# A change to a kernel

A Trainium2 kernel in Tile. Each change is traced through the code before it is run; then its result is given, and at the end why.

## The inputs

From the reference program:

~~~python
D_MODEL = 1024
BATCH = 1
SEQ = 512
DEPTH = 2
HEAD_DIM = 64
H_FOX = 8
H_SB = 8
N_HEADS = H_FOX + H_SB
MIX_WIDTH = N_HEADS * HEAD_DIM
ATTN_IN = 3 * MIX_WIDTH + H_FOX
CONV_WIDTH = D_MODEL
CONV_K = 3
FFN_CONV_K = 3
D_FF = 2816
Q_BLOCK = 128
N_ATTN = (DEPTH + 1) // 2
N_CONV = DEPTH // 2
EPS = 1e-6
kernel_name = 'fox_stickbreak_shortconv_hybrid'
_drawn_inputs = setup_inputs
def setup_inputs(seed: int = 0) -> dict:
    key = jax.random.key(seed)
    ks = jax.random.split(key, 20)
    f32 = jnp.float32
    out_scale = (2 * DEPTH) ** -0.5
    def normal(k, shape, scale):
        return scale * jax.random.normal(k, shape, f32)
    def gain(k, shape):
        return 1.0 + 0.05 * jax.random.normal(k, shape, f32)
    x = jax.random.normal(ks[0], (BATCH, SEQ, D_MODEL), f32)
    attn_norm = gain(ks[1], (N_ATTN, D_MODEL))
    attn_w_in = normal(ks[2], (N_ATTN, D_MODEL, ATTN_IN), D_MODEL ** -0.5)
    attn_f_bias = jnp.linspace(1.0, 6.0, H_FOX, dtype=f32)[None, :] + normal(ks[3], (N_ATTN, H_FOX), 0.1)
    fox_q_gain = gain(ks[4], (N_ATTN, HEAD_DIM))
    fox_k_gain = gain(ks[5], (N_ATTN, HEAD_DIM))
    sb_q_gain = gain(ks[6], (N_ATTN, HEAD_DIM))
    sb_k_gain = gain(ks[7], (N_ATTN, HEAD_DIM))
    attn_w_out = normal(ks[8], (N_ATTN, MIX_WIDTH, D_MODEL), out_scale * MIX_WIDTH ** -0.5)
    conv_norm = gain(ks[9], (N_CONV, D_MODEL))
    conv_w_in = normal(ks[10], (N_CONV, D_MODEL, 3 * CONV_WIDTH), D_MODEL ** -0.5)
    conv_kernel = normal(ks[11], (N_CONV, CONV_K, CONV_WIDTH), CONV_K ** -0.5)
    conv_w_out = normal(ks[12], (N_CONV, CONV_WIDTH, D_MODEL), out_scale * CONV_WIDTH ** -0.5)
    ffn_norm = gain(ks[13], (DEPTH, D_MODEL))
    ffn_w_up = normal(ks[14], (DEPTH, D_MODEL, 2 * D_FF), D_MODEL ** -0.5)
    ffn_conv = normal(ks[15], (DEPTH, FFN_CONV_K, 2 * D_FF), FFN_CONV_K ** -0.5)
    ffn_w_down = normal(ks[16], (DEPTH, D_FF, D_MODEL), out_scale * D_FF ** -0.5)
    return {
        'x': x,
        'attn_norm': attn_norm, 'attn_w_in': attn_w_in, 'attn_f_bias': attn_f_bias,
        'fox_q_gain': fox_q_gain, 'fox_k_gain': fox_k_gain,
        'sb_q_gain': sb_q_gain, 'sb_k_gain': sb_k_gain, 'attn_w_out': attn_w_out,
        'conv_norm': conv_norm, 'conv_w_in': conv_w_in, 'conv_kernel': conv_kernel,
        'conv_w_out': conv_w_out,
        'ffn_norm': ffn_norm, 'ffn_w_up': ffn_w_up, 'ffn_conv': ffn_conv, 'ffn_w_down': ffn_w_down,
    }
def setup_inputs(seed=0):
    import zlib
    import numpy as np
    out = dict(_drawn_inputs(seed))
    spreads = {}
    factors = {'attn_norm': 2.715,
     'fox_q_gain': 8.0,
     'fox_k_gain': 8.0,
     'sb_q_gain': 7.914,
     'sb_k_gain': 8.0,
     'ffn_norm': 2.938,
     'conv_norm': 3.864}
    for name, (base, spread) in spreads.items():
        noise = np.random.default_rng([zlib.crc32(name.encode()), seed]).standard_normal(out[name].shape)
        drawn = base * np.exp(spread * noise) if base else spread * noise
        out[name] = __import__('jax').numpy.asarray(drawn.astype(out[name].dtype))
    for name, factor in factors.items():
        out[name] = (out[name] * factor).astype(out[name].dtype)
    return out
~~~

## The kernel

This version passes the check below.

~~~python
from contextlib import ExitStack
import concourse.bass as bass
import concourse.tile as tile
from concourse import mybir
from concourse._compat import with_exitstack
from concourse.masks import make_identity
F32 = mybir.dt.float32
F32R = mybir.dt.float32r
BF16 = mybir.dt.bfloat16
I32 = mybir.dt.int32
AF = mybir.ActivationFunctionType
ALU = mybir.AluOpType
AX = mybir.AxisListType
P = 128
S = 512
NB = S // P
D = 1024
ND = D // P
DFF = 2816
NF = DFF // P
HD = 64
EPS = 1e-6
MASKED = -1.0e30
CHUNK = 1056
AHEAD = 2
PT = 2
WB = 4
PRE = 12.0
SUM_STEP = 0.6
WARM = 34
HEADS, NORM0 = 4.0, 4.6
SUMS, ROWS = 3.0, 5.0
NSUMS, NROWS = 4.0, 3.0
FILL1, FILL2 = 1.0, 2.6
@with_exitstack
def trunk(
    ctx: ExitStack,
    tc: tile.TileContext,
    x, attn_norm, attn_w_in, attn_f_bias, fox_q_gain, fox_k_gain, sb_q_gain, sb_k_gain,
    attn_w_out, conv_norm, conv_w_in, conv_kernel, conv_w_out, ffn_norm, ffn_w_up,
    ffn_conv, ffn_w_down, out,
):
    nc = tc.nc
    act, dve, pe, pool = nc.scalar, nc.vector, nc.tensor, nc.gpsimd
    const = ctx.enter_context(tc.tile_pool(name="const", bufs=1))
    wp = ctx.enter_context(tc.tile_pool(name="wp", bufs=3))
    work = ctx.enter_context(tc.tile_pool(name="work", bufs=2))
    tiny = ctx.enter_context(tc.tile_pool(name="tiny", bufs=4))
    ps = ctx.enter_context(tc.tile_pool(name="ps", bufs=3, space=bass.MemoryType.PSUM))
    n_ps = [0]
    def bank(tag):
        n_ps[0] += 1
        return ps.tile([P, S], F32, tag=tag, name=f"ps{tag}{n_ps[0]}", bufs={"a": 2, "b": 4, "c": 2}[tag])
    def f32(ap):
        return ap.bitcast(F32)
    blank = tiny.tile([P, P], BF16, tag="blank", name="blank", bufs=1)
    nc.vector.memset(blank, 0.0)
    xin_scope = ExitStack()
    xin = xin_scope.enter_context(tc.tile_pool(name="xin", bufs=1))
    x_tok = xin.tile([P, NB, D], F32, tag="x", name="x_tok")
    xr = x[0].rearrange("(b p) d -> p b d", p=P)
    first = xin.tile([8, P], F32, tag="first", name="first")
    act.dma_start(first, attn_norm[0].rearrange("(t p) -> t p", p=P))
    heads_in = xin.tile([4, P], F32, tag="heads_in", name="heads_in")
    def load_heads():
        for i, g in enumerate((fox_q_gain, fox_k_gain, sb_q_gain, sb_k_gain)):
            nc.gpsimd.dma_start(heads_in[i:i + 1, :].rearrange("o (j d) -> o j d", j=2), g[:, None, :].to_broadcast([1, 2, HD]))
    def load_x(q):
        nc.sync.dma_start(x_tok[:, :, q * 256:(q + 1) * 256], xr[:, :, q * 256:(q + 1) * 256])
    load_x(0)
    warm = tiny.tile([P, 1], F32, tag="warm", name="warm", bufs=1)
    act.activation(warm, blank[:, 0:1], AF.Copy)
    spare = wp.tile([P, CHUNK], F32, tag="raw", name="spare")
    small = spare[0:48, 0:P]
    f_bias = const.tile([P, 8], F32, tag="f_bias", name="f_bias")
    taps_in = spare[0:66, 512:1024].rearrange("p (i c) -> p i c", c=P)
    def load_small():
        q = nc.gpsimd
        q.dma_start(f_bias, attn_f_bias.to_broadcast([P, 8]))
        q.dma_start(small[0:16, :], ffn_norm.rearrange("l (t p) -> (l t) p", p=P))
        q.dma_start(small[16:24, :], conv_norm[0].rearrange("(t p) -> t p", p=P))
        q.dma_start(small[24:48, :], conv_kernel[0].rearrange("j (t p) -> (j t) p", p=P))
        for layer in range(2):
            rows = ffn_conv[layer].rearrange("j (t p) -> (j t) p", p=P)
            for half in range(2):
                q.dma_start(taps_in[:, 2 * layer + half, :], rows[66 * half:66 * (half + 1), :])
    ident = const.tile([P, P], F32, tag="ident", name="ident")
    make_identity(nc, ident)
    ident16 = const.tile([P, P], BF16, tag="ident16", name="ident16")
    make_identity(nc, ident16)
    masks = []
    for i in range(2):
        m = const.tile([P, P], BF16, tag=f"mask{i}", name=f"mask{i}")
        pool.memset(m, 0.0)
        pool.affine_select(out=m, in_=m, pattern=[[-1, P]], compare_op=ALU.is_ge, fill=MASKED, base=-i, channel_multiplier=1)
        masks.append(m)
    head_ones = const.tile([P, 2], F32, tag="head_ones", name="head_ones")
    pool.memset(head_ones, 0.0)
    pool.memset(head_ones[0:HD, 0:1], 1.0)
    pool.memset(head_ones[HD:P, 1:2], 1.0)
    ones = const.tile([P, 1], F32, tag="ones", name="ones")
    pool.memset(ones, 1.0)
    gains = const.tile([P, 48], F32, tag="gains", name="gains")
    taps = const.tile([P, 4 * 66], F32, tag="taps", name="taps")
    first_gains = const.tile([P, 8], F32, tag="first_gains", name="first_gains")
    head_gains = const.tile([P, 4], F32, tag="head_gains", name="head_gains")
    def load_gains():
        t = bank("c")
        pe.transpose(t[:, 0:48], small, ident[0:48, 0:48])
        dve.tensor_copy(gains, t[:, 0:48])
        t = bank("c")
        for i in range(4):
            pe.transpose(t[:, i * 66:(i + 1) * 66], taps_in[:, i, :], ident[0:66, 0:66])
        dve.tensor_copy(taps, t[:, 0:4 * 66])
    def load_head_gains():
        t = bank("c")
        pe.transpose(t[:, 0:4], heads_in, ident[0:4, 0:4])
        dve.tensor_copy(head_gains, t[:, 0:4])
        for i in (0, 2):
            dve.tensor_scalar(head_gains[:, i:i + 1], head_gains[:, i:i + 1], HD ** -0.5, None, op0=ALU.mult)
    def gain_of(norm, f):
        return gains[:, norm + f:norm + f + 1]
    def ffn_tap(layer, j, t):
        i = (layer * 3 + j) * 44 + t
        return taps[:, i:i + 1]
    def conv_tap(j, t):
        i = 24 + j * 8 + t
        return gains[:, i:i + 1]
    def behind(later, earlier):
        tc.add_manual_dep(
            later.ins, earlier.ins.name,
            mybir.DependencyInfo(mybir.DependencyClass.NoSync, mybir.DependencyReason.DATA), reason="order",
        )
    clock, later, fillers, quota = [0.0], [], [], [0.0]
    def spend(us):
        clock[0] += us
        while later and later[0][0] <= clock[0]:
            later.pop(0)[2]()
    def after(us, fn):
        later.append((clock[0] + us, len(later), fn))
        later.sort(key=lambda e: e[0])
    def flush():
        while later:
            later.pop(0)[2]()
    def fill(us):
        quota[0] += us
        while quota[0] > 0 and fillers:
            before = clock[0]
            if next(fillers[0], None) is None:
                fillers.pop(0)
            quota[0] -= clock[0] - before
    def run(gen):
        for _ in gen:
            pass
    wanted, ready, at, halve = [], [], [0], {}
    def want(dram, k0, nk, c0, n, *more):
        wanted.append((dram, k0, nk, (c0, n) + more))
    def load(i):
        dram, k0, nk, parts = wanted[i]
        n = sum(parts[1::2])
        raw = wp.tile([P, CHUNK], F32, tag="raw", name=f"raw{i}")
        hi = wp.tile([P, CHUNK], F32R, tag="whi", name=f"whi{i}", bufs=3)
        lo = wp.tile([P, CHUNK], F32R, tag="wlo", name=f"wlo{i}", bufs=3)
        v = raw[:, 0:nk * n].rearrange("p (k c) -> p k c", c=n)
        to = 0
        for c0, width in zip(parts[::2], parts[1::2]):
            with nc.allow_non_contiguous_dma(reason="eight columns"):
                nc.sync.dma_start(
                    v[:, :, to:to + width], dram[k0 * P:(k0 + nk) * P, c0:c0 + width].rearrange("(k p) c -> p k c", p=P))
            to += width
        def part(a, b):
            at_ = slice(a * n, b * n)
            made = act.activation(hi[:, at_], raw[:, at_], AF.Copy)
            dve.tensor_tensor(lo[:, at_], raw[:, at_], f32(hi[:, at_]), op=ALU.subtract)
            return made
        halve[i] = part, nk
        return [t[:, 0:nk * n].rearrange("p (k c) -> p k c", c=n) for t in (hi, lo)]
    def split_all(i, last=None):
        part, nk = halve.pop(i)
        made = part(0, nk)
        if last is not None:
            behind(made, last)
    def weights(ahead=AHEAD):
        while len(ready) < min(len(wanted), at[0] + 1 + ahead):
            ready.append(load(len(ready)))
            split_all(len(ready) - 1)
        at[0] += 1
        return ready[at[0] - 1]
    def mm3(acc, w, rhs, first, last):
        pe.matmul(acc, w[0], rhs[0], start=first, stop=False)
        pe.matmul(acc, w[0], rhs[1], start=False, stop=False)
        pe.matmul(acc, w[1], rhs[0], start=False, stop=last)
        spend(0.65)
    h = const.tile([P, ND, S], F32, tag="h", name="h")
    hs_hi = const.tile([P, ND, S], F32R, tag="hs_hi", name="hs_hi")
    hs_lo = const.tile([P, ND, S], F32R, tag="hs_lo", name="hs_lo")
    class Norm:
        def __init__(self, name, base):
            self.name, self.base = name, base
            self.row, self.held = None, []
            self.acc = work.tile([P, S], F32, tag="y", name=f"nacc_{name}") if name != "n0" else None
        def feed(self, f, src):
            g = gain_of(self.base, f)
            act.activation(hs_hi[:, f, :], src, AF.Copy, scale=g)
            dve.scalar_tensor_tensor(hs_lo[:, f, :], src, g, f32(hs_hi[:, f, :]), op0=ALU.mult, op1=ALU.subtract)
            if f == 0:
                act.activation(self.acc, src, AF.Square)
            else:
                sq = work.tile([P, S], F32, tag="sq", name=f"sq_{self.name}{f}")
                act.activation(sq, src, AF.Square)
                dve.tensor_tensor(self.acc, self.acc, sq, op=ALU.add)
        def scale(self, sums):
            v = tiny.tile([P, NB], F32, tag="nv", name=f"nv_{self.name}")
            dve.tensor_scalar(v, sums, 1.0 / D, EPS, op0=ALU.mult, op1=ALU.add)
            self.col = const.tile([P, NB], F32, tag="ncol", name=f"ncol_{self.name}", bufs=2)
            rsqrt(self.col, v, NB, self.name)
            if self.name != "n0":
                after(NROWS, self.spread)
        def spread(self):
            self.row = work.tile([P, S], F32, tag="nrow", name=f"nrow_{self.name}", bufs=1)
            t = bank("c")
            for b in range(NB):
                pe.transpose(t[:, b * P:(b + 1) * P], self.col[:, b:b + 1].to_broadcast([P, P]), ident)
            act.activation(self.row, t, AF.Copy)
            for fn in self.held:
                fn()
        def scaled(self, fn):
            if self.row is None:
                self.held.append(fn)
            else:
                fn()
        def finish(self):
            def sums(b, t):
                pe.matmul(t[:, b:b + 1], self.acc[:, b * P:(b + 1) * P], ones, start=True, stop=True)
                if b == NB - 1:
                    self.scale(t[:, 0:NB])
                else:
                    after(SUM_STEP, lambda: sums(b + 1, t))
            after(NSUMS, lambda: sums(0, bank("c")))
    def rsqrt(dst, v, n, name):
        def t(tag, dt=F32):
            return tiny.tile([P, n], dt, tag=f"{tag}{n}", name=f"{tag}_{name}")
        half = t("rh")
        dve.tensor_scalar(half, v, -0.5, None, op0=ALU.mult)
        shifted = t("rs", I32)
        dve.tensor_scalar(shifted, v.bitcast(I32), 1, None, op0=ALU.logical_shift_right)
        guess = t("rg", I32)
        dve.tensor_scalar(guess, shifted, -1, 0x5F3759DF, op0=ALU.mult, op1=ALU.add)
        y = guess.bitcast(F32)
        for i in range(3):
            a = t("ra")
            dve.tensor_tensor(a, y, y, op=ALU.mult)
            b = t("rb")
            dve.tensor_tensor(b, a, half, op=ALU.mult)
            z = dst if i == 2 else t("ry")
            dve.scalar_tensor_tensor(z, b, 1.5, y, op0=ALU.add, op1=ALU.mult)
            y = z
    def split(hi, lo, src):
        act.activation(hi, src, AF.Copy)
        dve.tensor_tensor(lo, src, f32(hi), op=ALU.subtract)
    def causal_conv(dst, src, tap):
        act.activation(dst, src, AF.Copy, scale=tap(2))
        for j in (1, 0):
            d = 2 - j
            dve.scalar_tensor_tensor(dst[:, d:], src[:, 0:S - d], tap(j), dst[:, d:], op0=ALU.mult, op1=ALU.add)
    w_in, w_out = attn_w_in[0], attn_w_out[0]
    QKV = 3 * D
    def want_qk(p):
        want(w_in, 0, 8, D + p * P, P)
        want(w_in, 0, 8, p * P, P)
    def want_v(g):
        for k in range(0, 8, 4):
            want(w_in, k, 4, 2 * D + g * 256, 256, *((QKV, 8) if g == 0 else ()))
    def want_out(g):
        for o in range(0, ND, 2):
            want(w_out, 4 * g, 4, o * P, 256)
    want_qk(0)
    for g, ps_ in enumerate(((1, 2), (3, 4), (5, 6), (7,))):
        if g == 0:
            want_v(0)
        for p_ in ps_:
            want_qk(p_)
        if g < 3:
            want_v(g + 1)
    want_out(0)
    want_out(1)
    def want_ffn(layer):
        for j in range(NF):
            want(ffn_w_up[layer], 0, 8, j * P, P)
            want(ffn_w_up[layer], 0, 8, DFF + j * P, P)
    def want_down():
        for o in range(ND):
            for k0, nk in ((0, 8), (8, 7), (15, 7)):
                want(ffn_w_down[0], k0, nk, o * P, P)
    def want_last():
        for c in range(2):
            for k in range(0, NF, 2):
                want(ffn_w_down[1], k, 2, c * 512, 512)
    want_ffn(0)
    want_down()
    for o in range(ND):
        for part in (2, 1, 0):
            want(conv_w_in[0], 0, 8, part * D + o * P, P)
    for o in range(ND):
        want(conv_w_out[0], 0, 8, o * P, P)
    want_ffn(1)
    want_last()
    def hs(k):
        return hs_hi[:, k, :], hs_lo[:, k, :]
    def products(acc, w):
        for k in range(ND):
            mm3(acc, (w[0][:, k, :], w[1][:, k, :]), hs(k), k == 0, k == ND - 1)
            yield 1
    def project(acc, w):
        run(products(acc, w))
    def mixed(g):
        return (ap_.tile([P, 4, S], F32R, tag="o_hi", name=f"o_hi{g}", bufs=2),
                ap_.tile([P, 4, S], F32R, tag=("o_lo", "dl")[g], name=f"o_lo{g}"))
    def choose():
        one = const.tile([P, 4, 4], F32, tag="one", name="one")
        pool.memset(one, 0.0)
        for j in range(4):
            for e in range(2):
                pool.affine_select(
                    out=one[:, j, :], in_=one[:, j, :], pattern=[[-1, 4]], compare_op=ALU.not_equal,
                    fill=1.0, base=-(e * HD + 4 * j), channel_multiplier=1,
                )
        both = const.tile([P, 2, 4], F32, tag="both", name="both")
        pool.tensor_tensor(both, one[:, 0::2, :], one[:, 1::2, :], op=ALU.add)
        two = const.tile([P, 4, 2], F32, tag="two", name="two")
        pool.tensor_tensor(two, one[:, :, 0:2], one[:, :, 2:4], op=ALU.add)
        by = const.tile([P, 4], F32, tag="by", name="by")
        pool.tensor_tensor(by, two[:, :, 0], two[:, :, 1], op=ALU.add)
        cols = const.tile([P, 4], F32, tag="cols", name="cols")
        pool.tensor_tensor(cols[:, 0:2], by[:, 0:2], by[:, 2:4], op=ALU.add)
        pool.tensor_tensor(cols[:, 2:4], by[:, 0::2], by[:, 1::2], op=ALU.add)
        pool.tensor_scalar(cols[:, 3:4], cols[:, 3:4], -1.0, None, op0=ALU.mult)
        sel = {n: cols[:, i:i + 1] for i, n in enumerate(("hi", "lo", "q", "-k"))}
        for p in range(4):
            sel["q", p], sel["k", p] = (both[:, i, p:p + 1] for i in range(2))
        return sel
    gate = const.tile([P, NB, 8], F32, tag="gate", name="gate")
    def log_gate():
        m, e = (tiny.tile([P, NB, 8], F32, tag=n, name=n, bufs=1) for n in ("gm", "ge"))
        dve.scalar_tensor_tensor(e, gate, -1.0, gate, op0=ALU.mult, op1=ALU.max)
        act.activation(e, e, AF.Exp, scale=-1.0)
        act.activation(e, e, AF.Ln, bias=1.0)
        dve.tensor_scalar(m, gate, 0.0, None, op0=ALU.min)
        dve.tensor_tensor(m, m, e, op=ALU.subtract)
        wide = work.tile([P, S], F32, tag="u0", name="fwide").rearrange("p (b c) -> p b c", b=NB)
        pool.memset(wide, 0.0)
        src = m.rearrange("p b (q e) -> p b e q", e=2)
        for j in range(4):
            dve.tensor_copy(wide.rearrange("p b (e c) -> p b e c", e=2)[:, :, :, 4 * j:4 * j + 4], src)
        after(5.0, lambda: decay(wide))
    def decay(wide):
        t = bank("c")
        for b in range(NB):
            pe.transpose(t[:, b * P:(b + 1) * P], wide[:, b, :], ident)
        cum = work.tile([P, S], F32, tag="y", name="cum")
        dve.tensor_tensor_scan(cum, t, wide.rearrange("p b c -> p (b c)"), 0.0, op0=ALU.add, op1=ALU.bypass)
        hi = aw.tile([P, S], F32R, tag="qk_hi0", name="fhi")
        lo = aw.tile([P, S], F32R, tag="qk_lo0", name="flo")
        split(hi, lo, cum)
        dve.tensor_scalar(f32(lo), f32(lo), sel["lo"], None, op0=ALU.mult)
        both = work.tile([P, S], F32, tag="u0", name="fboth")
        dve.scalar_tensor_tensor(both, f32(hi), sel["hi"], f32(lo), op0=ALU.mult, op1=ALU.add)
        for p in range(4):
            dve.tensor_scalar(dl[:, p, :], both, sel["q", p], sel["k", p], op0=ALU.mult, op1=ALU.add)
        dve.tensor_scalar(dr, both, sel["-k"], sel["q"], op0=ALU.mult, op1=ALU.add)
        done.add("decay")
    v_tiles = {}
    def values(g):
        ws = [weights(), weights(AHEAD - 1)]
        v = v_tiles[g] = ap_.tile([P, NB, 4, 2, HD], F32R, tag="v", name=f"v{g}", bufs=2)
        n = 256 if g else 264
        for b in range(NB):
            acc = bank("a")
            tok = slice(b * P, (b + 1) * P)
            for k in range(ND):
                w = ws[k // 4]
                mm3_rhs(acc[:, 0:n], (hs_hi[:, k, tok], hs_lo[:, k, tok]), (w[0][:, k % 4, :], w[1][:, k % 4, :]), k == 0, k == ND - 1)
                spend(0.33)
                yield 1
            r = norm.col[:, b:b + 1]
            src = acc[:, 0:256].rearrange("p (h d) -> p h d", d=HD)
            act.activation(v[:, b, :, 0, :], src, AF.Copy, scale=r)
            dve.scalar_tensor_tensor(v[:, b, :, 1, :], src, r, f32(v[:, b, :, 0, :]), op0=ALU.mult, op1=ALU.subtract)
            if g == 0:
                dve.scalar_tensor_tensor(gate[:, b, :], acc[:, 256:264], r, f_bias, op0=ALU.mult, op1=ALU.add)
        done.add(("v", g))
    def mm3_rhs(acc, lhs, w, first, last):
        pe.matmul(acc, lhs[0], w[0], start=first, stop=False)
        pe.matmul(acc, lhs[0], w[1], start=False, stop=False)
        pe.matmul(acc, lhs[1], w[0], start=False, stop=last)
    rx2 = const.tile([P, NB], F32, tag="rx2", name="rx2")
    def square_norm():
        dve.tensor_tensor(rx2, norm.col, norm.col, op=ALU.mult)
        dve.tensor_scalar(rx2, rx2, 1.0 / HD, None, op0=ALU.mult)
    halves, q_scale, done = {}, {}, set()
    def need(what):
        while what not in done:
            assert fillers
            fill(0.5)
    def queries_keys(p):
        fox = p < 4
        v = tiny.tile([P, NB, 2, 2], F32, tag="qv", name=f"qv{p}")
        r = tiny.tile([P, NB, 2, 2], F32, tag="qr", name=f"qr{p}")
        kept, got = {}, {}
        halves[p] = got
        def pair(i):
            got[i] = [aw.tile([P, S], F32R, tag=f"qk_{n}{i}", name=f"qk_{n}{p}{i}", bufs=2) for n in ("hi", "lo")]
            return got[i]
        def sums(i, sq, b, t):
            pe.matmul(t[:, 2 * b:2 * b + 2], sq[:, b * P:(b + 1) * P], head_ones, start=True, stop=True)
            if b == NB - 1:
                dve.tensor_tensor(
                    v[:, :, i, :], t[:, 0:2 * NB].rearrange("p (b h) -> p b h", b=NB),
                    rx2[:, :, None].to_broadcast([P, NB, 2]), op=ALU.mult,
                )
                if i == 1:
                    scales()
            else:
                after(SUM_STEP, lambda: sums(i, sq, b + 1, t))
        def scales():
            vf, rf = (t.rearrange("p b i h -> p (b i h)") for t in (v, r))
            dve.tensor_scalar(vf, vf, EPS, None, op0=ALU.add)
            rsqrt(rf, vf, 16, f"qk{p}")
            rf = r.rearrange("p b i h -> p b (i h)")
            dve.tensor_tensor(rf, rf, norm.col[:, :, None].to_broadcast([P, NB, 4]), op=ALU.mult)
            if not fox:
                s = q_scale[p] = aw.tile([P, 2, NB, 2], F32, tag="qscale", name=f"qscale{p}", bufs=3)
                dve.tensor_copy(s[:, 0], r[:, :, 1, :])
                dve.tensor_scalar(s[:, 1], r[:, :, 1, :], -1.0, None, op0=ALU.mult)
            wides = {}
            for i in kept:
                wides[i] = work.tile([P, S], F32, tag="u0", name=f"qwide{p}{i}").rearrange("p (b h d) -> p b h d", b=NB, h=2)
                dve.tensor_copy(wides[i], r[:, :, i, :][:, :, :, None].to_broadcast([P, NB, 2, HD]))
            after(ROWS, lambda: rows(wides))
        def rows(wides):
            for i in kept:
                t = bank("c")
                for b in range(NB):
                    pe.transpose(t[:, b * P:(b + 1) * P], wides[i][:, b].rearrange("p h d -> p (h d)"), ident)
                n = work.tile([P, S], F32, tag="y", name=f"qn{p}{i}")
                dve.tensor_tensor(n, kept[i], t, op=ALU.mult)
                split(*pair(i), n)
            done.add(("qk", p))
        for i in range(2):
            acc = bank("a")
            yield from products(acc, weights())
            sq = work.tile([P, S], F32, tag="sq", name=f"sq_{p}{i}")
            act.activation(sq, acc, AF.Square)
            g = head_gains[:, (0 if fox else 2) + (1 - i):][:, 0:1]
            if i == 1 and not fox:
                hi, lo = pair(i)
                act.activation(hi, acc, AF.Copy, scale=g)
                dve.scalar_tensor_tensor(lo, acc, g, f32(hi), op0=ALU.mult, op1=ALU.subtract)
            else:
                kept[i] = work.tile([P, S], F32, tag="u1", name=f"qk{p}{i}", bufs=3)
                act.activation(kept[i], acc, AF.Copy, scale=g)
            after(SUMS, lambda i=i, sq=sq: sums(i, sq, 0, bank("c")))
    def logits(p, b):
        fox = p < 4
        need(("qk", p))
        need("decay")
        (k_hi, k_lo), (q_hi, q_lo) = (halves[p][i] for i in range(2))
        n = (b + 1) * P
        wide = max(n, 256)
        tok = slice(b * P, n)
        ss = [bank("b") for _ in range(2)]
        for step, (ql, kl) in enumerate(((q_hi, k_hi), (q_hi, k_lo), (q_lo, k_hi))):
            for e in range(2):
                rows = slice(e * HD, (e + 1) * HD)
                pe.matmul(ss[e][:, 0:wide], ql[rows, tok], kl[rows, 0:wide], start=step == 0, stop=False)
        if fox:
            for e in range(2):
                rows = slice(e * HD, (e + 1) * HD)
                pe.matmul(ss[e][:, 0:wide], dl[rows, p, tok], dr[rows, 0:wide], start=False, stop=False)
        for e in range(2):
            pe.matmul(ss[e][:, tok], ident16, masks[0 if fox else 1], start=False, stop=True)
        spend((4 if fox else 3) * wide * 0.00044 + 0.12)
        ws = []
        for e in range(2):
            s = ss[e]
            w = aw.tile([P, S], F32, tag="w", name=f"w{p}{b}{e}", bufs=WB)
            ws.append(w)
            if fox:
                top = tiny.tile([P, 1], F32, tag="top", name=f"top{p}{b}{e}")
                dve.reduce_max(top, s[:, 0:n], axis=AX.X, negate=True)
                total = tiny.tile([P, 1], F32, tag="total", name=f"total{p}{b}{e}")
                act.activation(w[:, 0:n], s[:, 0:n], AF.Exp, bias=top, accum_out=total)
                inv = tiny.tile([P, 1], F32, tag="inv", name=f"inv{p}{b}{e}")
                dve.reciprocal(inv, total)
                dve.tensor_scalar(w[:, 0:n], w[:, 0:n], inv, None, op0=ALU.mult)
            else:
                scale = q_scale[p]
                rest = aw.tile([P, S], F32, tag="rest", name=f"rest{p}{b}{e}")
                act.activation(rest[:, 0:n], s[:, 0:n], AF.Sigmoid, scale=scale[:, 1, b, e:e + 1])
                act.activation(w[:, 0:n], s[:, 0:n], AF.Sigmoid, scale=scale[:, 0, b, e:e + 1])
                back = rest[:, 1:n][:, ::-1]
                dve.tensor_tensor_scan(back, back, back, 1.0, op0=ALU.mult, op1=ALU.bypass)
                dve.tensor_tensor(w[:, 0:n - 1], w[:, 0:n - 1], rest[:, 1:n], op=ALU.mult)
        return ws
    pts = {}
    def turn(p, b, ws):
        half, n = b // 2, (b + 1) * P
        if b % 2 == 0:
            pts[p, half] = []
            for e in range(2):
                both = [aw.tile([P, NB, 256], F32R, tag=f"pt{i}", name=f"pt{p}{half}{e}{i}", bufs=PT) for i in range(2)]
                for t in both:
                    pool.memset(f32(t[:, 2 * half + 1, 0:P]), 0.0)
                pts[p, half].append(both)
        at_ = slice((b % 2) * P, (b % 2 + 1) * P)
        for e in range(2):
            t = bank("c")
            for k in range(b + 1):
                pe.transpose(t[:, k * P:(k + 1) * P], ws[e][:, k * P:(k + 1) * P], ident)
            src = t[:, 0:n].rearrange("p (k q) -> p k q", q=P)
            hi, lo = pts[p, half][e]
            act.activation(hi[:, 0:b + 1, at_], src, AF.Copy)
            dve.tensor_tensor(lo[:, 0:b + 1, at_], src, f32(hi[:, 0:b + 1, at_]), op=ALU.subtract)
        spend(0.22 * (b + 1))
    def weigh(p, half):
        need(("v", p // 2))
        v = v_tiles[p // 2]
        acc = bank("a")
        to = slice(half * 256, (half + 1) * 256)
        last = 2 * half + 1
        for e in range(2):
            hi, lo = pts[p, half][e]
            for k in range(last + 1):
                w = v[:, k, 2 * (p % 2) + e].rearrange("p i d -> p (i d)")
                pe.matmul(acc[:, e * 256:(e + 1) * 256], w, hi[:, k, :], start=k == 0, stop=False)
                pe.matmul(acc[:, e * 256:(e + 1) * 256], w, lo[:, k, :], start=False, stop=k == last)
        spend(0.44 * (last + 1))
        if p == 4 and half == 0:
            o_tiles[1] = mixed(1)
        o_hi, o_lo = o_tiles[p // 4]
        total = work.tile([P, S], F32, tag="y", name=f"o{p}{half}")[:, 0:256]
        for e in range(2):
            own, other = (slice(i * HD, (i + 1) * HD) for i in (e, 1 - e))
            cols = slice(e * 256, (e + 1) * 256)
            act.activation(total[own, :], acc[other, cols], AF.Copy)
            dve.tensor_tensor(total[own, :], acc[own, cols], total[own, :], op=ALU.add)
        split(o_hi[:, p % 4, to], o_lo[:, p % 4, to], total)
    def output(g, done):
        o_hi, o_lo = o_tiles[g]
        for o in range(ND):
            if o % 2 == 0:
                w = weights()
            acc = bank("a")
            c = slice((o % 2) * P, (o % 2 + 1) * P)
            for k in range(4):
                mm3(acc, (w[0][:, k, c], w[1][:, k, c]), (o_hi[:, k, :], o_lo[:, k, :]), k == 0, k == 3)
                yield 1
            done(o, acc)
    def residual(o, acc):
        dve.tensor_tensor(h[:, o, :], acc, h[:, o, :], op=ALU.add)
    t = bank("c")
    for _ in range(WARM):
        pe.matmul(t[:, 0:P], blank, blank, start=True, stop=True)
    t = bank("c")
    pe.transpose(t[:, 0:8], first, ident[0:8, 0:8])
    dve.tensor_copy(first_gains, t[:, 0:8])
    norm = Norm("n0", 0)
    sums0 = const.tile([P, NB], F32, tag="sums0", name="sums0")
    taken = {}
    def take(f):
        t = taken[f] = bank("bbbbccbb"[f])
        for b in range(NB):
            pe.transpose(t[:, b * P:(b + 1) * P], x_tok[:, b, f * P:(f + 1) * P], ident)
        g = first_gains[:, f:f + 1]
        made = act.activation(hs_hi[:, f, :], t, AF.Copy, scale=g)
        dve.scalar_tensor_tensor(hs_lo[:, f, :], t, g, f32(hs_hi[:, f, :]), op0=ALU.mult, op1=ALU.subtract)
        return made
    def keep(f):
        t = taken.pop(f)
        if f % 2:
            act.activation(h[:, f, :], t, AF.Copy)
        else:
            dve.tensor_copy(h[:, f, :], t)
    def squares(b):
        sq = xin.tile([P, D], F32, tag="sq0", name=f"sq0{b}")
        behind(act.activation(sq, x_tok[:, b, :], AF.Square, accum_out=sums0[:, b:b + 1]), last_taken)
    ready.append(load(0))
    for q in range(1, 4):
        load_x(q)
    for i in range(1, 1 + AHEAD):
        ready.append(load(i))
    load_heads()
    after(HEADS, load_head_gains)
    qk0 = queries_keys(0)
    part, nk = halve.pop(0)
    for f in range(0, ND, 2):
        for i in range(2):
            last_taken = take(f + i)
            if f == 0:
                part(i * nk // 2, (i + 1) * nk // 2)
        if f == 2:
            keep(0)
            keep(1)
        for i in range(2):
            next(qk0)
    for i in range(1, 1 + AHEAD):
        split_all(i, last_taken)
    for f in range(2, ND):
        after(0.6 * (f - 1), lambda f=f: keep(f))
    for b in range(NB):
        after(0.5 + b, lambda b=b: squares(b))
    after(NORM0, lambda: (norm.scale(sums0), square_norm()))
    for k in range(ND):
        next(qk0)
    flush()
    xin_scope.close()
    attn = ExitStack()
    ap_ = attn.enter_context(tc.tile_pool(name="attn", bufs=1))
    aw = attn.enter_context(tc.tile_pool(name="aw", bufs=2))
    o_tiles = {0: mixed(0)}
    dl = ap_.tile([P, 4, S], F32R, tag="dl", name="dl")
    dr = ap_.tile([P, S], F32R, tag="dr", name="dr")
    sel = choose()
    run(qk0)
    load_small()
    run(values(0))
    log_gate()
    load_gains()
    for g, ps_ in enumerate(((1, 2), (3, 4), (5, 6), (7,))):
        fillers.extend(queries_keys(p) for p in ps_)
        if g < 3:
            fillers.append(values(g + 1))
    blocks = [(p, b) for p in range(8) for b in range(NB)]
    waiting = {}
    fill(PRE)
    for g in range(len(blocks) + 2):
        if g < len(blocks):
            waiting[g] = logits(*blocks[g])
            fill(FILL1)
        if g >= 2 and blocks[g - 2][1] % 2:
            p, b = blocks[g - 2]
            weigh(p, b // 2)
            if (p, b) == (3, 3):
                fillers.append(output(0, residual))
        if 1 <= g <= len(blocks):
            turn(*blocks[g - 1], waiting.pop(g - 1))
            fill(FILL2)
    fill(1e9)
    def residual_out(o, acc, nxt):
        dve.tensor_tensor(h[:, o, :], acc, h[:, o, :], op=ALU.add)
        nxt.feed(o, h[:, o, :])
    norm = Norm("n1", 0)
    run(output(1, lambda o, acc: residual_out(o, acc, norm)))
    norm.finish()
    attn.close()
    def up(layer, norm, a_hi, a_lo):
        def gate(j, accs):
            u = []
            for half, acc in enumerate(accs):
                y = work.tile([P, S], F32, tag="y", name=f"y{layer}{j}{half}")
                dve.tensor_tensor(y, acc, norm.row, op=ALU.mult)
                t = work.tile([P, S], F32, tag=f"u{half}", name=f"u{layer}{j}{half}", bufs=2 + half)
                causal_conv(t, y, lambda i: ffn_tap(layer, i, half * NF + j))
                u.append(t)
            act.activation(u[0], u[0], AF.Silu)
            dve.tensor_tensor(u[0], u[0], u[1], op=ALU.mult)
            split(a_hi[:, j, :], a_lo[:, j, :], u[0])
        for j in range(NF):
            accs = []
            for half in range(2):
                accs.append(bank("ab"[half]))
                project(accs[-1], weights())
            norm.scaled(lambda j=j, accs=accs: gate(j, accs))
    def mlp_tiles(pool_):
        return [pool_.tile([P, NF, S], F32R, tag=f"a{i}", name=f"a_{i}") for i in range(2)]
    with tc.tile_pool(name="mlp0", bufs=1) as mp:
        a_hi, a_lo = mlp_tiles(mp)
        up(0, norm, a_hi, a_lo)
        norm = Norm("n2", 16)
        for o in range(ND):
            acc = bank("ab"[o % 2])
            k = 0
            for nk in (8, 7, 7):
                w = weights()
                for kk in range(nk):
                    mm3(acc, (w[0][:, kk, :], w[1][:, kk, :]), (a_hi[:, k, :], a_lo[:, k, :]), k == 0, k == NF - 1)
                    k += 1
            residual_out(o, acc, norm)
        norm.finish()
    with tc.tile_pool(name="mix", bufs=1) as mp:
        y_hi = mp.tile([P, ND, S], F32R, tag="y_hi", name="y_hi")
        y_lo = mp.tile([P, ND, S], F32R, tag="y_lo", name="y_lo")
        def mix(o, accs, norm):
            u, c, b_ = accs
            y = work.tile([P, S], F32, tag="y", name=f"cy{o}")
            dve.tensor_tensor(y, u, norm.row, op=ALU.mult)
            cg = work.tile([P, S], F32, tag="u0", name=f"cc{o}")
            dve.tensor_tensor(cg, c, norm.row, op=ALU.mult)
            dve.tensor_tensor(y, cg, y, op=ALU.mult)
            t = work.tile([P, S], F32, tag="u1", name=f"ct{o}", bufs=3)
            causal_conv(t, y, lambda i: conv_tap(i, o))
            bg = work.tile([P, S], F32, tag="u0", name=f"cb{o}")
            dve.tensor_tensor(bg, b_, norm.row, op=ALU.mult)
            dve.tensor_tensor(t, t, bg, op=ALU.mult)
            split(y_hi[:, o, :], y_lo[:, o, :], t)
        for o in range(ND):
            accs = []
            for part in range(3):
                accs.append(bank("bab"[part]))
                project(accs[-1], weights())
            norm.scaled(lambda o=o, accs=accs: mix(o, accs, norm))
        norm = Norm("n3", 8)
        for o in range(ND):
            w = weights()
            acc = bank("ab"[o % 2])
            for k in range(ND):
                mm3(acc, (w[0][:, k, :], w[1][:, k, :]), (y_hi[:, k, :], y_lo[:, k, :]), k == 0, k == ND - 1)
            residual_out(o, acc, norm)
        norm.finish()
    with tc.tile_pool(name="mlp1", bufs=1) as mp:
        a_hi, a_lo = mlp_tiles(mp)
        up(1, norm, a_hi, a_lo)
        for c in range(2):
            accs = [bank("ab"[b % 2]) for b in range(NB)]
            kept = {}
            def step(k, b, w):
                tok = slice(b * P, (b + 1) * P)
                mm3_rhs(accs[b], (a_hi[:, k, tok], a_lo[:, k, tok]),
                        (w[0][:, k % 2, :], w[1][:, k % 2, :]), k == 0, k == NF - 1)
            def residual_in(b):
                t = bank("c")
                for f in range(4):
                    pe.transpose(t[:, f * P:(f + 1) * P], h[:, 4 * c + f, b * P:(b + 1) * P], ident)
                kept[b] = work.tile([P, S], F32, tag=("y", "u0")[b // 2], name=f"r{c}{b}")
                act.activation(kept[b], t, AF.Copy)
            k0 = NF - 2 * (AHEAD + 1)
            for k in range(k0):
                if k % 2 == 0:
                    w = weights()
                for b in range(NB):
                    step(k, b, w)
                if k % 2 and k // 2 < NB:
                    residual_in(k // 2)
            ws = [weights(AHEAD - i) for i in range(AHEAD + 1)]
            for b in range(NB):
                for k in range(k0, NF):
                    step(k, b, ws[(k - k0) // 2])
                dve.tensor_tensor(kept[b], accs[b], kept[b], op=ALU.add)
                nc.sync.dma_start(out[0, b * P:(b + 1) * P, c * 512:(c + 1) * 512], kept[b])
_INS = [
    "x", "attn_norm", "attn_w_in", "attn_f_bias", "fox_q_gain", "fox_k_gain", "sb_q_gain", "sb_k_gain",
    "attn_w_out", "conv_norm", "conv_w_in", "conv_kernel", "conv_w_out", "ffn_norm", "ffn_w_up",
    "ffn_conv", "ffn_w_down",
]
def kernel(**inputs):
    import numpy as np
    import concourse.bacc as bacc
    from concourse.bass_utils import run_bass_kernel_spmd
    nc = bacc.Bacc("TRN2", target_bir_lowering=False, num_devices=1)
    arrays, args = {}, []
    for name in _INS:
        a = np.ascontiguousarray(inputs[name])
        arrays[f"in_{name}"] = a
        args.append(nc.dram_tensor(f"in_{name}", a.shape, mybir.dt.from_np(a.dtype), kind="ExternalInput").ap())
    args.append(nc.dram_tensor("out_0", (1, S, D), F32, kind="ExternalOutput").ap())
    with tile.TileContext(nc) as tc:
        trunk(tc, *args)
    r = run_bass_kernel_spmd(nc, [arrays], core_ids=[0])
    return r.results[0]["out_0"]
~~~

## The check

Each version is built for the chip and then run in the instruction-level simulator with its race detector on. The run must end, and the outputs must be finite and agree with the reference within bounds. A version can fail by a data race, a semaphore race, a deadlock, NaN or inf, wrong values, a read of memory that it has not written, or a refusal by the build. The simulator fills memory that was never written with NaN and refuses most reads of bytes that still belong to an earlier tile. Tile gives a tile its slot at its first write; tiles of one tag take their slots in the order in which the code first writes them, while other ready work may be reordered; a deadlock over slots is found when the kernel is built.

## Change 1, to the kernel above

~~~diff
--- before.py
+++ after.py
@@ -720,33 +720,47 @@
     with tc.tile_pool(name="mlp1", bufs=1) as mp:
         a_hi, a_lo = mlp_tiles(mp)
         up(1, norm, a_hi, a_lo)
+        def turned_out(f):
+            t = mp.tile([P, S], F32, tag="turned", name=f"turned{f}", bufs=2)
+            dve.transpose(t, h[:, f, :])
+            for i in range(4):
+                c = f * P + 32 * i
+                with nc.allow_non_contiguous_dma(reason="blocks of 32 by 32"):
+                    act.dma_start(
+                        out[0, :, c:c + 32].rearrange("(j r) c -> r j c", r=32),
+                        t[32 * i:32 * (i + 1), :].rearrange("r (j c) -> r j c", c=32))
         for c in range(2):
-            accs = [bank("ab"[b % 2]) for b in range(NB)]
+            accs = []
+            for b in range(NB):
+                n = S // 2 if c == 1 and b == NB - 1 else S
+                accs.append([(bank("ab"[b % 2])[:, 0:n], slice(i, i + n)) for i in range(0, S, n)])
             kept = {}
-            def step(k, b, w):
+            def step(k, b, w, part=None):
                 tok = slice(b * P, (b + 1) * P)
-                mm3_rhs(accs[b], (a_hi[:, k, tok], a_lo[:, k, tok]),
-                        (w[0][:, k % 2, :], w[1][:, k % 2, :]), k == 0, k == NF - 1)
+                for acc, cols in accs[b] if part is None else [part]:
+                    mm3_rhs(acc, (a_hi[:, k, tok], a_lo[:, k, tok]),
+                            (w[0][:, k % 2, cols], w[1][:, k % 2, cols]), k == 0, k == NF - 1)
             def residual_in(b):
-                t = bank("c")
-                for f in range(4):
-                    pe.transpose(t[:, f * P:(f + 1) * P], h[:, 4 * c + f, b * P:(b + 1) * P], ident)
                 kept[b] = work.tile([P, S], F32, tag=("y", "u0")[b // 2], name=f"r{c}{b}")
-                act.activation(kept[b], t, AF.Copy)
+                act.dma_start(kept[b], out[0, b * P:(b + 1) * P, c * 512:(c + 1) * 512])
             k0 = NF - 2 * (AHEAD + 1)
             for k in range(k0):
                 if k % 2 == 0:
                     w = weights()
                 for b in range(NB):
                     step(k, b, w)
-                if k % 2 and k // 2 < NB:
-                    residual_in(k // 2)
+                if c == 0 and k < ND:
+                    turned_out(k)
+                if k >= ND and k < ND + NB:
+                    residual_in(k - ND)
             ws = [weights(AHEAD - i) for i in range(AHEAD + 1)]
             for b in range(NB):
-                for k in range(k0, NF):
-                    step(k, b, ws[(k - k0) // 2])
-                dve.tensor_tensor(kept[b], accs[b], kept[b], op=ALU.add)
-                nc.sync.dma_start(out[0, b * P:(b + 1) * P, c * 512:(c + 1) * 512], kept[b])
+                for part in accs[b]:
+                    for k in range(k0, NF):
+                        step(k, b, ws[(k - k0) // 2], part)
+                    acc, cols = part
+                    dve.tensor_tensor(kept[b][:, cols], acc, kept[b][:, cols], op=ALU.add)
+                    nc.sync.dma_start(out[0, b * P:(b + 1) * P, c * 512 + cols.start:c * 512 + cols.stop], kept[b][:, cols])
 _INS = [
     "x", "attn_norm", "attn_w_in", "attn_f_bias", "fox_q_gain", "fox_k_gain", "sb_q_gain", "sb_k_gain",
     "attn_w_out", "conv_norm", "conv_w_in", "conv_kernel", "conv_w_out", "ffn_norm", "ffn_w_up",
~~~

### Trace

1. The diff, hunk by hunk.
 - `turned_out(f)` is new. It takes a tile of tag `turned` in pool `mlp1` ([128, 512] F32, two slots), runs a Vector transpose of `h[:, f, :]`, and issues four `act.dma_start` writes into `out`.
 - `accs` becomes a list of lists of (PSUM view, column slice). For c=1, b=3 it holds two 256-column parts.
 - `step` gains `part`, and its weight columns are now cut by `cols`.
 - `residual_in` loses its four PE transposes, its tag "c" bank and its ScalarE copy. `kept[b]` is now filled by a DMA that reads `out`.
 - The calls move: `turned_out(k)` runs at c=0 for k<8, and `residual_in(k - 8)` at k=8..11.
 - The tail loops over parts, with the add and the store cut by `cols`.

2. Is the index map of the turned residual right? By the Trainium skill's VectorE page, the DVE transpose turns each 32x32 block independently and leaves it in its own place. `h` holds features on partitions and tokens along the row. So t[32i+r, 32j+q] = h[32i+q, f, 32j+r], which is feature 128f+32i+q of token 32j+r. The DMA source `t[32 * i:32 * (i + 1), :].rearrange("r (j c) -> r j c", c=32)` has shape [32, 16, 32]. The destination `out[0, :, c:c + 32].rearrange("(j r) c -> r j c", r=32)` is [32, 16, 32], with token 32j+r and column 128f+32i+q.
 - Trip f=0, i=0 covers columns 0..31.
 - Trip f=3, i=2 covers columns 448..479 from partitions 64..95.
 - Trip f=7, i=3 covers columns 992..1023 from partitions 96..127.
 The 32 trips cover all 1024 columns once, for all 512 tokens. The maps agree.

3. Does the local `c` damage the outer loop's `c`? It is assigned inside `turned_out`, so it is local there. `residual_in` reads the outer `c`, 0 then 1. No damage.

4. Operand legality. The transpose reads one SBUF F32 tensor and writes SBUF F32, both starting at partition 0. Both dims, 128 and 512, are multiples of 32. A 4-byte element is not excluded by anything printed, though the skill's timing is for bf16 and it does not state fp32 support. This leaves a small doubt. The DMAs are plain F32 copies from the ACT queue. The SBUF side steps partitions in dim 0 only, and j and c stay inside the row. Each run is 128 bytes, so one DMA has 32*16=512 runs, far below the descriptor limit. No destination element is named twice.

5. Is there SBUF room for `turned`? `mlp1` holds 2*22*512*4 = 90112 bytes per partition, and `turned` adds 2*2048 = 4096, giving 94208. The `attn` and `aw` pools, closed earlier and stacked on the same outer pools, held:
 - `attn`: o_hi 16384, o_lo 8192, dl 8192, dr 2048, v 16384, sum 51200.
 - `aw`: qk 16384, qscale 192, w 8192, rest 4096, pt 16384, sum 45248.
 Together these are 96448. The `const`, `wp`, `work` and `tiny` pools were all open in that phase, so 94208 in their place stays below a peak that already fits.

6. PSUM. For c=0, tags a, b, a, b give four one-part entries. For c=1, b=0,1,2 take a, b, a, and b=3 has n=256, so `range(0, 512, 256)` calls `bank("b")` twice. That is two "a" slots of 2 and three "b" slots of 4. The c=0 banks are released by their adds, which depend on nothing in c=1. Each half has its own bank, so the `start` of one cannot clear the written-bits of the other.

7. Accumulation. At k=0..15 `step(k, b, w)` with `part=None` covers every part, and k=0 starts each. In the tail, `[part]` runs k=16..21 for that part only, with `ws[0]`, `ws[0]`, `ws[1]`, `ws[1]`, `ws[2]`, `ws[2]`, and k=21 stops. Weight use per c is 8 + 3 = 11 pairs, as `want_last` lists. For the second half `w[0][:, k % 2, 256:512]` lies in the 512-wide row. The matmul is 256 wide into `[:, 0:256]`. The add takes `acc` with `kept[b][:, 256:512]` and stores to columns 768..1023. Shapes match.

8. Who writes what `residual_in` reads? At c=0, k=8, b=0 it reads `out[0, 0:128, 0:512]`. The writers are `turned_out(0..3)`, traced at k=0..3. At c=1, k=11, b=3 it reads `out[0, 384:512, 512:1024]`, written by `turned_out(4..7)` at c=0. All eight calls are traced before the first read, since k<8 precedes k=8. The c=0 stores touch columns 0..511 only, so no c=1 read picks up a finished value in place of a residual.

9. Is the DRAM read held behind the DRAM writes? Both are on the ACT queue, but the skill's DMA page says two DMAs through one engine are not ordered and only the full completion count means the data landed. A wait must therefore come from Tile's dependency tracking. `out` is a kernel argument, not a pool tile. Tile records RAW, WAR and WAW for each traced instruction and promises all semaphores, and DRAM is one of its memory spaces. The printed lines contain no hand-made wait and no opt-out for `out`. If plain DRAM tensors enter the access history, the read waits for its writers. If they do not, this is a race. The first reading fits the promise that no synchronisation burden remains.

10. Final store against earlier accesses of `out`. The store reads `kept[b]` after the add, the add waits for the DMA into `kept[b]`, and that DMA waits for the turned writes under step 9. WAR and WAW therefore follow through the SBUF tile. Coarse overlap tracking would add c=1 reads waiting on c=0 stores, which is harmless.

11. Can slots or queues lock? `turned2` needs the four DMAs of `turned0`, which depend only on its transpose. In c=0, `kept[0]`, `kept[1]` (y) and `kept[2]`, `kept[3]` (u0) fill two slots each, after the gate tiles of `up` are consumed. In c=1, `kept[0]` waits on the ACT queue for the c=0 store of `kept[0]`. That store needs c=0 matmuls whose weights were split by earlier ACT work. Later weight splits behind that read are not needed by c=0. No cycle appears.

12. Do removed lines carry a needed order? The transposes and tag "c" banks vanish together with their only consumers. `h` has its last write in the n3 residual adds, whose tile dependency holds the new Vector reads.

13. Weighing: index map, space, banks, accumulation and slots all close. The riskiest new access is `act.dma_start(kept[b], out[0, b * P:(b + 1) * P, c * 512:(c + 1) * 512])`, closed by Tile's tracking of the earlier traced writes to `out`. A smaller doubt is the fp32 `dve.transpose(t, h[:, f, :])`. The forecast is a pass, with a data race through `out` as the main alternative.

Verdict before the run: it passes the check (chance of passing: 79 in 100).

### Result

The version passed the check. It also gave the right result on a Trainium2 chip.

## Why change 1 passed

A near version deadlocked:

~~~text
DeadlockException: Deadlock detected!
Tile psa377_9664 (needed by I-9693, InstMatmult from kernel.py::393) is waiting for a slot of tag 'a' of pool 'ps' (bufs=2); all of that tag's slots are held by psa373_9660, psa375_9662.
Tile whi190_9715 (needed by I-9718, InstActivation from kernel.py::173) is waiting for a slot of tag 'whi' of pool 'wp' (bufs=3); all of that tag's slots are held by whi187_9667, whi188_9673, whi189_9679.
Tile raw193_9822 (needed by I-9825, InstDMACopy from kernel.py::168) is waiting for a slot of tag 'raw' of pool 'wp' (bufs=3); all of that tag's slots are held by raw190_9714, raw191_9750, raw192_9786.
[cut]
~~~

From that version to this one:

~~~diff
--- before.py
+++ after.py
@@ -731,7 +731,8 @@
                         t[32 * i:32 * (i + 1), :].rearrange("r (j c) -> r j c", c=32))
         for c in range(2):
-            accs = [[(bank("ab"[b % 2]), slice(0, S))] for b in range(NB)]
-            if c == 1:
-                accs[-1] = [(bank("ab"[i])[:, 0:S // 2], slice(i * S // 2, (i + 1) * S // 2)) for i in range(2)]
+            accs = []
+            for b in range(NB):
+                n = S // 2 if c == 1 and b == NB - 1 else S
+                accs.append([(bank("ab"[b % 2])[:, 0:n], slice(i, i + n)) for i in range(0, S, n)])
             kept = {}
             def step(k, b, w, part=None):
~~~

The easiest break was PSUM slots at `c == 1`. Partial sums opened at `k == 0` stay open until the adds after k=21, so all of them must fit at once. `bank` gives tag "a" 2 slots, "b" 4. Here `bank("ab"[b % 2])` puts both halves of b=3 in "b": "a" holds b=0 and b=2, "b" holds b=1 and the two halves, 3 of 4.

The near version first made a, b, a, b, then replaced the last entry with `bank("ab"[i])`, one half in "a". That made three live "a" tiles. The numbering fits: the message has `psa373_9660` and `psa375_9662` holding tag 'a' (b=0, b=2) and `psa377_9664` waiting for a slot (the first half). The holders free their slots only at their adds, which need the weights of `whi190_9715` and later; that tile waits for a slot held by `whi187_9667`, `whi188_9673` and `whi189_9679`, which the waiting matmuls of `psa377_9664` still have to read. The `raw193_9822` line is likely the weight stream backed up behind it.

The rule, from the code and the message: accumulators of one tag that have to be open together, as here where they share weight tiles streamed through 3 slots, must not exceed its `bufs`. Tile found that deadlock while building, so the near version gave no program.

The DRAM round trip through `out` also held: the race detector reported nothing, and the chip result was right.

The trace in hindsight. Step 6 decided it, counting "two "a" slots of 2 and three "b" slots of 4". Step 9 rested on a guess, "If plain DRAM tensors enter the access history"; the clean race-detector run settles that the reads of `out` are ordered behind the turned writes here. Step 4's doubt, that the skill "does not state fp32 support" for the transpose, is settled by the simulator and chip results for this shape. The main alternative weighed in step 13, a race through `out`, is not in the passing version. Step 11 asked about slots without the banks, but step 6 had already closed those.

To carry over. When an accumulator is split into parts that stay open across a whole loop, count the live PSUM tiles per tag against that tag's `bufs`, and look at which tag each part takes.
